# A change to a kernel

A Trainium2 kernel in Tile. Each change is traced through the code before it is run; then its result is given, and at the end why.

## The inputs

From the reference program:

~~~python
D_MODEL = 1024
BATCH = 1
SEQ = 1024
DEPTH = 1
DEC_BATCH = 1
DEC_SEQ = 256
PAST_LEN = 128
D_CONV = D_MODEL
CONV_WIDTH = 3
D_MLSTM = D_MODEL
N_MLSTM_HEADS = 4
HEAD_DIM = D_MLSTM // N_MLSTM_HEADS
CHUNK = 128
N_GATE_SLOTS = 4
D_IN = 4 * D_CONV + 5 * D_MLSTM + N_GATE_SLOTS * N_MLSTM_HEADS + 2 * D_MODEL
EPS = 1e-6
NEG_BIG = -1e30
kernel_name = "hybrid_conv_mlstm_bidir_encoder"
_drawn_inputs = setup_inputs
def setup_inputs(seed: int = 0) -> dict:
    key = jax.random.key(seed)
    ks = jax.random.split(key, 20)
    f32 = jnp.float32
    D = D_MODEL
    nrm = lambda k, shape, s: jax.random.normal(k, shape, f32) * s
    forget_base = 3.0 + jnp.linspace(0.0, 3.0, N_MLSTM_HEADS, dtype=f32)
    b_gates = jnp.stack([
        nrm(ks[0], (DEPTH, N_MLSTM_HEADS), 0.1),
        forget_base + nrm(ks[1], (DEPTH, N_MLSTM_HEADS), 0.1),
        nrm(ks[2], (DEPTH, N_MLSTM_HEADS), 0.1),
        forget_base + nrm(ks[3], (DEPTH, N_MLSTM_HEADS), 0.1),
    ], axis=1)
    return {
        "x_prompt": nrm(ks[4], (BATCH, SEQ, D), 1.0),
        "x_sample": nrm(ks[5], (DEC_BATCH, DEC_SEQ, D), 1.0),
        "c_prompt": nrm(ks[6], (BATCH, D), 1.0),
        "c_sample": nrm(ks[7], (DEC_BATCH, D), 1.0),
        "w_ada": nrm(ks[8], (DEPTH, D, 3 * D), 0.1 * D ** -0.5),
        "b_ada": nrm(ks[9], (DEPTH, 3 * D), 0.02),
        "norm_g": 1.0 + nrm(ks[10], (DEPTH, D), 0.02),
        "w_in": nrm(ks[11], (DEPTH, D, D_IN), D ** -0.5),
        "b_gates": b_gates,
        "conv_w": nrm(ks[12], (DEPTH, CONV_WIDTH, D_CONV), CONV_WIDTH ** -0.5),
        "conv_b": nrm(ks[13], (DEPTH, D_CONV), 0.02),
        "mh_norm_g": 1.0 + nrm(ks[14], (DEPTH, D_MLSTM), 0.02),
        "w_proj_conv": nrm(ks[15], (DEPTH, D_CONV, D), D_CONV ** -0.5),
        "w_proj_mlstm": nrm(ks[16], (DEPTH, D_MLSTM, D), D_MLSTM ** -0.5),
        "w_out": nrm(ks[17], (DEPTH, D, D), D ** -0.5),
        "final_norm_g": 1.0 + nrm(ks[18], (D,), 0.02),
    }
def setup_inputs(seed=0):
    import zlib
    import numpy as np
    out = dict(_drawn_inputs(seed))
    spreads = {}
    factors = {'b_ada': 6.929,
     'norm_g': 8.0,
     'b_gates': 4.101,
     'conv_b': 172.109,
     'mh_norm_g': 200.0,
     'w_proj_mlstm': 3.117,
     'final_norm_g': 22.149}
    for name, (base, spread) in spreads.items():
        noise = np.random.default_rng([zlib.crc32(name.encode()), seed]).standard_normal(out[name].shape)
        drawn = base * np.exp(spread * noise) if base else spread * noise
        out[name] = jnp.asarray(drawn.astype(out[name].dtype))
    for name, factor in factors.items():
        out[name] = (out[name] * factor).astype(out[name].dtype)
    return out
~~~

## The kernel

This version passes the check below. Parts that the changes do not touch are left out, as marked.

~~~python
from contextlib import ExitStack
from itertools import chain
import concourse.bass as bass
import concourse.tile as tile
from concourse import mybir
from concourse.masks import make_identity
from concourse._compat import with_exitstack
F32 = mybir.dt.float32
F32R = mybir.dt.float32r
AF = mybir.ActivationFunctionType
ALU = mybir.AluOpType
DRAM = bass.MemoryType.DRAM
PSUM = bass.MemoryType.PSUM
P = 128
D = 1024
KT = D // P
T0, T1 = 1024, 256
T = T0 + T1
NH = 4
HD = 256
NC = T // P
# ... lines 22 to 26 left out
TH2 = T // 2
TQ = T // 4
SEQS = [(0, 8), (8, 2)]
CB, CC, CX, CZ, CQ, CK, CV, CO, CMZ, CGP, CGM = (
# ... lines 31 to 40 left out
):
    nc = tc.nc
    V, A, G, PE = nc.vector, nc.scalar, nc.gpsimd, nc.tensor
    dma = nc.sync.dma_start
# ... lines 45 to 48 left out
    win = w_in[0].rearrange("(k p) n -> p k n", p=P)
    wada = w_ada[0].rearrange("(k p) n -> p k n", p=P)
# ... lines 51 to 53 left out
    const = ctx.enter_context(tc.tile_pool(name="const", bufs=1))
    dram = ctx.enter_context(tc.tile_pool(name="dram", bufs=1, space=DRAM))
    pstack = ctx.enter_context(ExitStack())
    misc = [pstack.enter_context(tc.tile_pool(name="psA", bufs=2, space=PSUM))]
    def misc_tile():
        return misc[0].tile([P, 512], F32, tag="misc", name="misc")
    a_dr = dram.tile([P, P], F32, name="a_dr")
    zc_dr = dram.tile([D, T], F32, name="zc_dr")
    gb_dr = dram.tile([2, D], F32, name="gb_dr")
    yc_dr = [dram.tile([D, T], F32, name="yc_dr" + part) for part in "HL"]
    kn_dr = [dram.tile([T, D], F32, name="kn_dr" + part) for part in "HL"]
    ex_dr = dram.tile([NH * NC // 2, P, 4 * P], F32, name="ex_dr")
    ym_dr = dram.tile([D, T], F32, name="ym_dr")
    og_dr = dram.tile([D, T], F32, name="og_dr")
    th_dr = dram.tile([2 * D, T], F32, name="th_dr")
    qT_dr = dram.tile([D, T], F32, name="qT_dr")
    kT_dr = dram.tile([D, T], F32, name="kT_dr")
    v_dr = dram.tile([T, D], F32, name="v_dr")
    ident = const.tile([P, P], F32, name="ident")
    make_identity(nc, ident[:])
    masks = const.tile([P, 2, P], F32, name="masks")
    G.memset(masks[:], 0.0)
    G.affine_select(out=masks[:, 0, :], in_=masks[:, 0, :], pattern=[[-1, P]], compare_op=ALU.is_ge,
                    fill=NEG, base=0, channel_multiplier=1)
    G.affine_select(out=masks[:, 1, :], in_=masks[:, 1, :], pattern=[[1, P]], compare_op=ALU.is_ge,
                    fill=NEG, base=0, channel_multiplier=-1)
    ones = const.tile([P, P], F32, name="ones")
# ... lines 81 to 83 left out
    RC, RNG, RMH, RCW, RCB, RSH, NR = 0, 16, 24, 32, 56, 64, 80
# ... lines 85 to 93 left out
    cols = const.tile([P, P], F32, name="cols")
# ... lines 95 to 99 left out
    V.tensor_scalar(out=mhq[:], in0=cols[:, RMH:RMH + 8], scalar1=0.25, scalar2=None, op0=ALU.mult)
    cwh = const.tile([P, 32], F32, name="cwh")
    V.tensor_scalar(out=cwh[:], in0=cols[:, RCW:RCW + 32], scalar1=0.5, scalar2=None, op0=ALU.mult)
    gcol = const.tile([P, 4, 2, NH, NC], F32, name="gcol")
    decay = const.tile([P, 2, NH, NC], F32, name="decay")
    HC = NH * NC
# ... lines 106 to 113 left out
        V.tensor_tensor(out=t[:], in0=r[:], in1=r[:], op=ALU.mult)
        V.tensor_tensor(out=t[:], in0=t[:], in1=v, op=ALU.mult)
        V.tensor_scalar(out=t[:], in0=t[:], scalar1=-0.5, scalar2=1.5, op0=ALU.mult, op1=ALU.add)
        V.tensor_tensor(out=out, in0=t[:], in1=r[:], op=ALU.mult)
    def load_pair(pool, src, ca, cb, bufs):
        raws = []
        for j in range(2):
            raw = pool.tile([P, 4, 2 * P], F32, tag="raw", bufs=bufs, name="raw")
            if cb == ca + P:
                dma(raw[:], src[:, 4 * j:4 * j + 4, ca:ca + 2 * P])
            else:
                dma(raw[:, :, 0:P], src[:, 4 * j:4 * j + 4, ca:ca + P])
                dma(raw[:, :, P:2 * P], src[:, 4 * j:4 * j + 4, cb:cb + P])
            raws.append(raw)
        return raws
    def split_w(pool, src, eng, shape=(P, 4, P)):
        wh = pool.tile(list(shape), F32R, tag="wh", name="wh")
        wl = pool.tile(list(shape), F32R, tag="wl", name="wl")
        A.copy(wh[:], src)
        eng.tensor_tensor(out=wl[:], in0=src, in1=fp(wh[:]), op=ALU.subtract)
        return wh, wl
# ... lines 135 to 139 left out
    wp = wstack.enter_context(tc.tile_pool(name="wp", bufs=4))
# ... lines 141 to 145 left out
    b11, b22, b12, b21 = ([half() for _ in range(4)] for _ in range(4))
    sstack = ctx.enter_context(ExitStack())
    psX = pstack.enter_context(tc.tile_pool(name="psX", bufs=1, space=PSUM))
    def acc2():
        return psX.tile([P, 2, 512], F32, tag="acc", bufs=3, name="accx")
    lo_, hi_ = slice(0, TH2), slice(TH2, T)
# ... lines 152 to 154 left out
    xs = xsstack.enter_context(tc.tile_pool(name="xs", bufs=2))
    hand = ctx.enter_context(ExitStack())
    hand.enter_context(tc.manual_schedule(engines={e.engine for e in (V, A, G, PE, nc.sync)}))
    was, xin = [], []
    def load_x(c):
        xin.append(xs.tile([P, D], F32, tag="xin", bufs=9, name="xin"))
        dma(xin[c][:], x_rows(c))
    def load_a(n):
        raw = wp.tile([P, KT, P], F32, tag="raw", bufs=3, name="raw")
# ... lines 164 to 179 left out
        V.tensor_scalar(out=ssq[:, s], in0=ssq[:, s], scalar1=1.0 / D, scalar2=EPS, op0=ALU.mult, op1=ALU.add)
# ... lines 181 to 209 left out
    V.tensor_tensor(out=cst[:, :, 2:4], in0=cv_, in1=fp(cst[:, :, 0:2]), op=ALU.subtract)
# ... lines 211 to 215 left out
    def ada(kt):
        split = [kt < 7, True]
        parts = [None, None]
        for h in range(2):
            if split[h]:
                hs = slice(h * D, (h + 1) * D)
# ... lines 222 to 246 left out
    w0 = split_a(0)
# ... lines 248 to 259 left out
    bias = cols[:, RSH:RSH + 16].rearrange("p (h k) -> p h k", h=2).unsqueeze(3).to_broadcast([P, 2, KT, 2])
    V.tensor_tensor(out=modT[:], in0=pmc[:, :, :, 0, :], in1=bias, op=ALU.add)
    V.tensor_tensor(out=modT[:], in0=pmc[:, :, :, 1, :], in1=modT[:], op=ALU.add)
    V.scalar_tensor_tensor(out=s1[:], in0=modT[:, 1], scalar=1.0,
                           in1=cols[:, RNG:RNG + 8].unsqueeze(2).to_broadcast([P, KT, 2]), op0=ALU.add, op1=ALU.mult)
    V.tensor_copy(shf[:], modT[:, 0])
    adstack.close()
    hstack = ctx.enter_context(ExitStack())
    hp = hstack.enter_context(tc.tile_pool(name="hp", bufs=1, side="right"))
    B = {(0, 0): quarter(hp, "b00"), (1, 0): quarter(hp, "b10"), (1, 1): quarter(hp, "b11")}
    def product(w, mv):
        acc = acc2()
        wh, wl = w
        for k in range(4):
            mh, ml = MOV[mv, 0](k), MOV[mv, 1](k)
            for n, (st_, m_) in enumerate(((wh, mh), (wh, ml), (wl, mh))):
                for q in range(2):
                    PE.matmul(acc[:, q, 0:TQ], st_[:, k, :], m_[:, q * TQ:(q + 1) * TQ],
                              start=k == 0 and n == 0, stop=k == 3 and n == 2)
        return acc[:, :, 0:TQ]
    def two(ap):
        return ap.rearrange("p (q t) -> p q t", q=2)
# ... lines 282 to 330 stand in the diff
        V.scalar_tensor_tensor(out=out, in0=th, scalar=1.0, in1=x, op0=ALU.add, op1=ALU.mult)
    def keep(t):
        pass
# ... lines 334 to 415 stand in the diff
                                    op=ALU.subtract)
# ... lines 417 to 442 stand in the diff
                for k in range(4):
                    for n in range(2):
                        m = MOV[mv, n](k)
                        for q in range(2):
                            PE.matmul(acc[0:32, q, 0:TQ], gw[:, k0 + k, :], m[:, q * TQ:(q + 1) * TQ],
                                      start=i + k + n == 0, stop=i == len(terms) - 1 and k == 3 and n == 1)
# ... lines 449 to 462 stand in the diff
            for t, kind_ in ((f, 1), (i_, 0)):
                o = t[:, d].rearrange("p (h c) -> p h c", c=NC)
                V.tensor_copy(o, pgv[:, 0, kind_, d])
                V.tensor_tensor(out=o, in0=pgv[:, 1, kind_, d], in1=o, op=ALU.add)
        yield
        V.scalar_tensor_tensor(out=e[:], in0=f[:], scalar=-1.0, in1=f[:], op0=ALU.mult, op1=ALU.min)
        A.activation(e[:], e[:], AF.Exp, bias=zero[:, 0:1], scale=1.0)
        V.tensor_scalar(out=s[:], in0=e[:], scalar1=2.0, scalar2=None, op0=ALU.add)
        V.reciprocal(s[:], s[:])
        V.tensor_tensor(out=s[:], in0=s[:], in1=e[:], op=ALU.mult)
        V.tensor_tensor(out=z[:], in0=s[:], in1=s[:], op=ALU.mult)
        V.tensor_scalar(out=q[:], in0=z[:], scalar1=1.0 / 15.0, scalar2=None, op0=ALU.mult)
        for k in (13, 11, 9, 7, 5, 3):
            V.scalar_tensor_tensor(out=q[:], in0=q[:], scalar=1.0 / k, in1=z[:], op0=ALU.add, op1=ALU.mult)
        V.scalar_tensor_tensor(out=q[:], in0=q[:], scalar=1.0, in1=s[:], op0=ALU.add, op1=ALU.mult)
        V.tensor_scalar(out=f[:], in0=f[:], scalar1=0.0, scalar2=None, op0=ALU.min)
        V.scalar_tensor_tensor(out=f[:], in0=q[:], scalar=-2.0, in1=f[:], op0=ALU.mult, op1=ALU.add)
        yield
        tri = gt.tile([P, 2, P], F32, name="tri")
        for d in range(2):
            V.tensor_scalar(out=tri[:, d, :], in0=masks[:, 1 - d, :], scalar1=0.0, scalar2=None, op0=ALU.is_ge)
# ... lines 484 to 493 stand in the diff
        V.memset(ac[:], 0.0)
        acv = ac[:].rearrange("p (d x) -> p d x", d=2)[:, :, 0:HC]
# ... lines 496 to 501 stand in the diff
        cm = gt.tile([P, P], F32, name="cm")
        V.tensor_tensor_scan(out=cm[0:64, :], data0=ar[0:64, :], data1=ar[0:64, :], initial=-3e38,
# ... lines 504 to 514 stand in the diff
        st2 = gt.tile([1, 2, 2, HC], F32, name="st2")
        amr = gt.tile([1, 2, HC], F32, name="amr")
        V.tensor_copy(amr[:], pm_[0:1, 0:P].rearrange("p (d x) -> p d x", d=2)[:, :, 0:HC])
        sm = gt.tile([1, 2, HC], F32, name="sm")
        V.tensor_tensor(out=sm[:], in0=amr[:], in1=bl[:], op=ALU.add)
        d0 = gt.tile([1, 2, HC], F32, name="d0")
        d1 = gt.tile([1, 2, HC], F32, name="d1")
        V.memset(d0[:], NEG)
        V.memset(d1[:], 0.0)
        def hc(t, d):
            return t[:, d].rearrange("p (h c) -> p h c", c=NC)
        for (c0, n) in SEQS:
            for dst, src in ((d0, bl), (d1, sm)):
                V.tensor_copy(hc(dst, 0)[:, :, c0 + 1:c0 + n], hc(src, 0)[:, :, c0:c0 + n - 1])
                V.tensor_copy(hc(dst, 1)[:, :, c0:c0 + n - 1], hc(src, 1)[:, :, c0 + 1:c0 + n])
        V.tensor_tensor_scan(out=st2[:, 0, 0, :], data0=d0[:, 0, :], data1=d1[:, 0, :], initial=0.0,
                             op0=ALU.add, op1=ALU.max)
        V.tensor_tensor_scan(out=st2[:, 0, 1, ::-1], data0=d0[:, 1, ::-1], data1=d1[:, 1, ::-1], initial=0.0,
                             op0=ALU.add, op1=ALU.max)
# ... lines 534 to 539 stand in the diff
        V.tensor_tensor(out=Gm[:], in0=pc[:, 0:P].rearrange("p (d x) -> p d x", d=2)[:, :, 0:HC], in1=mg[:, 0],
                        op=ALU.max)
        def kind(k):
            return gcol[:, k].rearrange("p d h c -> p d (h c)")
        V.tensor_scalar(out=kind(0), in0=Gm[:], scalar1=-1.0, scalar2=None, op0=ALU.mult)
        V.tensor_tensor(out=kind(1), in0=mg[:, 0], in1=Gm[:], op=ALU.subtract)
        V.tensor_tensor(out=kind(2), in0=b[:], in1=Gm[:], op=ALU.add)
        V.tensor_tensor(out=kind(3), in0=acv, in1=mg[:, 1], op=ALU.subtract)
        dv = decay[:].rearrange("p d h c -> p d (h c)")
        V.tensor_tensor(out=dv, in0=mg[:, 0], in1=mg[:, 1], op=ALU.subtract)
        for t, sc in ((kind(1), 1.0), (kind(2), -1.0), (kind(3), 1.0), (dv, 1.0)):
            A.activation(t, t, AF.Exp, bias=zero[:, 0:1], scale=sc)
# ... lines 552 to 597 stand in the diff
        eng.tensor_tensor(out=pair[1], in0=src, in1=fp(pair[0]), op=ALU.subtract)
    def sub(out, a, b, eng, op=ALU.subtract):
        eng.tensor_tensor(out=out, in0=a, in1=b, op=op)
    MOV = {}
    for part in range(2):
        MOV["b11", part] = lambda k, part=part: B[0, 0][part][:, k, :]
        MOV["b21", part] = lambda k, part=part: B[1, 0][part][:, k, :]
        MOV["b22", part] = lambda k, part=part: B[1, 1][part][:, k, :]
        MOV["t2", part] = lambda k, part=part: t2t[part][:, k, :]
        MOV["t3", part] = lambda k, part=part: t3t[part][:, k, :]
        MOV["t1", part] = lambda k, part=part: t1t[k][part][:]
        MOV["t4", part] = lambda k, part=part: t4t[k][part][:]
    with tc.tile_pool(name="r1", bufs=8, side="right") as ring[0]:
        def fill(n, ps):
            o = qtile()[:]
            V.tensor_tensor(out=two(o), in0=ps, in1=two(pre[n]), op=ALU.add)
            save(n, lo_)(o)
# ... lines 615 to 621 left out
        fills.extend(load_a(n) for n in (2, 4, 6))
# ... lines 623 to 634 left out
        pre, p1s = {}, {}
# ... lines 636 to 640 left out
        w1 = split_a(1)
# ... lines 642 to 649 left out
        for i in range(4):
            high(part(B[1, 0], i), b21[i][:])
            low(part(B[1, 0], i), b21[i][:], (G, V)[i % 2])
        corner_1(2, w1)
        corner_1_out(2)
        x2, x3, x1, x4 = b11, b22, b12, b21
        ps = {}
        for i in range(5):
            if i < 4:
                for k, act in ((4 + i, True), (i, False)):
                    px = [misc_tile(), misc_tile()] if i % 2 == 0 and act else [(w := acc2())[:, 0, :], w[:, 1, :]]
                    px = [turn(cs, k, p) for cs, p in zip((G2, G3), px)]
                    for smp, cs in enumerate((G2, G3)):
                        affine(place(cs, k), px[smp], k, smp, act)
            if i:
                high(part(B[1, 1], i - 1), b22[i - 1][:])
                low(part(B[1, 1], i - 1), b22[i - 1][:], V)
        xsstack.close()
        sp = sstack.enter_context(tc.tile_pool(name="sp", bufs=1))
# ... lines 669 to 676 stand in the diff
        for i in range(4):
            sub(x3[i][:], b22[i][:], b12[i][:], V)
            sub(x1[i][:], b12[i][:], b11[i][:], G)
        for i in range(5):
            if i < 4:
                sub(x2[i][:], x3[i][:], b11[i][:], V, ALU.add)
                high(part(t2t, i), x2[i][:])
            if i:
                low(part(t2t, i - 1), x2[i - 1][:], V)
            if i == 1:
# ... lines 687 to 693 stand in the diff
        for i in range(4):
            high(part(t3t, i), x3[i][:])
            low(part(t3t, i), x3[i][:], V)
            if i == 3:
                corner_1_out(6)
        fill(4, ps[4])
        ps[6] = product(w3[1], "b21")
        t1t, t4t = ([(half(F32R), half(F32R)) for _ in range(4)] for _ in range(2))
        def pair(t):
            return t[0][:], t[1][:]
        for i in range(4):
            high(pair(t1t[i]), x1[i][:])
            low(pair(t1t[i]), x1[i][:], G)
            sub(x4[i][:], b21[i][:], x2[i][:], V)
        fill(6, ps[6])
# ... lines 709 to 747 stand in the diff
    pstack.close()
    bstack = ctx.enter_context(ExitStack())
    misc[0] = bstack.enter_context(tc.tile_pool(name="psB", bufs=3, space=PSUM))
    psM = bstack.enter_context(tc.tile_pool(name="psM", bufs=1, space=PSUM))
    def acc_tile():
        return psM.tile([P, 512], F32, tag="acc", bufs=2, name="acc")
    yp = ctx.enter_context(tc.tile_pool(name="yp", bufs=8, side="right"))
    mstack = ctx.enter_context(ExitStack())
    qkv = mstack.enter_context(tc.tile_pool(name="qkv", bufs=1))
    qcbs = [qkv.tile([P, NC - 2, HD + 2], F32, name=f"qcb{i}") for i in range(2)]
    Cbuf = [qkv.tile([P, 2, HD + 2], F32, name=f"C{d}") for d in range(2)]
    ssqms, rstms = ([qkv.tile([P, NC], F32, name=f"{nm}{i}") for i in range(2)] for nm in ("ssqm", "rstm"))
    kTs, vNs, qTs = [None, None], [None, None], [None, None]
    for i in (1, 0):
        kTs[i] = qkv.tile([P, 2, T], F32, name=f"kT{i}")
        vNs[i] = qkv.tile([P, NC, HD + 2], F32, name=f"vN{i}")
# ... lines 764 to 769 left out
    def load_head(h, what):
        i, hs = h % 2, slice(h * HD, (h + 1) * HD)
# ... lines 772 to 781 left out
    mp_ = mstack.enter_context(tc.tile_pool(name="ml", bufs=2))
    def split(pool, src, tag, shape, bufs=2, leng=V):
        H = pool.tile(shape, F32R, tag=tag + "H", bufs=bufs, name=tag + "H")
# ... lines 785 to 788 left out
    class Sweep:
        def __init__(self, h, d):
            self.h, self.d = h, d
            self.kT, self.vN, self.qT = (x[h % 2] for x in (kTs, vNs, qTs))
            if d:
                self.todo = [c for c0, n in SEQS for c in range(c0 + n - 1, c0, -1)]
            else:
                self.todo = [c for c0, n in SEQS for c in range(c0, c0 + n - 1)]
            self.ahead = [self.prep(self.todo.pop(0))]
# ... lines 798 to 842 left out
    def forward(h):
        vN, kT, qT, qcb, ssqm = (x[h % 2] for x in (vNs, kTs, qTs, qcbs, ssqms))
        sw = Sweep(h, 0)
        def chunk_pair(c0, n, g):
            abc = abcs.pop(0)
# ... lines 848 to 881 left out
            def tail2(j):
                c = g + j
                pv = misc_tile()
# ... lines 885 to 899 left out
        def load_abc(g):
            abc = mp_.tile([P, 2, 2, P], F32, tag="abc", name="abc")
# ... lines 902 to 906 left out
        for (c0, n) in SEQS:
            for g in range(c0, c0 + n, 2):
                it, k = chunk_pair(c0, n, g), 0
# ... lines 910 to 925 left out
    def mlstm_out(h, tbs):
        vN, ssqm, rstm = (x[h % 2] for x in (vNs, ssqms, rstms))
        c0, c1 = tbs[0][0] // P, (tbs[-1][0] + tbs[-1][1]) // P
        sv, rv = ssqm[:, c0:c1], rstm[:, c0:c1]
        V.tensor_scalar(out=sv, in0=sv, scalar1=1.0 / HD, scalar2=EPS, op0=ALU.mult, op1=ALU.add)
# ... lines 931 to 933 left out
        for (t0, tn) in tbs:
            for db in range(2):
                mh = mhq[:, 2 * h + db:2 * h + db + 1]
                r0 = h * HD + db * P
# ... lines 938 to 946 left out
    def load_y(src, t0):
        v = src[:].rearrange("(k p) t -> p k t", p=P)
        res = []
        for k in range(0, KT, 2):
            yH, yL = (yp.tile([P, 2, TH2], F32R, tag="y", name="y") for _ in range(2))
            raw = yr.tile([P, 2, TH2], F32, tag="yraw", name="yraw")
# ... lines 953 to 972 left out
    def zc_units():
        for (t0, tn) in HBS:
            y = []
            for k in range(0, KT, 2):
                y.append(tuple(yp.tile([P, 2, TH2], F32R, tag="y", name="y") for _ in range(2)))
                for t, src in zip(y[-1], yc_dr):
                    dma(fp(t[:]), src[:].rearrange("(k p) t -> p k t", p=P)[:, k:k + 2, t0:t0 + tn])
            for n, q, acc in proj_y(wpc, y, acc_tile):
                if q == 0:
                    th = yp.tile([P, TH2], F32, tag="th", bufs=2, name="th")
# ... lines 983 to 989 left out
    def drain(it):
        for _ in it:
            pass
    yr = mstack.enter_context(tc.tile_pool(name="yr", bufs=1, side="right"))
# ... lines 994 to 998 left out
    for k, _ in enumerate(backward(0)):
        for _ in range(BACK[k]):
            next(fill, None)
    out = iter(())
    for h in range(NH):
        last = h + 1 == NH
        back = iter(())
        for k, _ in enumerate(forward(h)):
# ... lines 1007 to 1037 left out
    yr = ctx.enter_context(tc.tile_pool(name="yr2", bufs=1))
    def acc_d():
        return psD.tile([P, 512], F32, tag="acc", name="accd")
    def merge(t0, y, mH, mL):
        for n, q, acc in proj_y(wpm, y, acc_d):
            if q == 0:
                th = yp.tile([P, TH2], F32, tag="th", bufs=2, name="th")
# ... lines 1045 to 1107 left out
                raw = wp.tile([P, 4, 2 * P], F32, tag="raw", bufs=3, name="raw")
# ... lines 1109 to 1151 left out
    arrays, args = {}, []
# ... lines 1153 to 1163 left out
~~~

## The check

Each version is built for the chip and then run in the instruction-level simulator with its race detector on. The run must end, and the outputs must be finite and agree with the reference within bounds. A version can fail by a data race, a semaphore race, a deadlock, NaN or inf, wrong values, a read of memory that it has not written, or a refusal by the build. The simulator fills memory that was never written with NaN and refuses most reads of bytes that still belong to an earlier tile. Tile gives a tile its slot at its first write; tiles of one tag take their slots in the order in which the code first writes them, while other ready work may be reordered; a deadlock over slots is found when the kernel is built.

## Change 1, to the kernel above

~~~diff
--- before.py
+++ after.py
@@ -282,49 +282,119 @@
     ring = [None]
     def qtile():
         return ring[0].tile([P, TH2], F32, tag="q", name="q")
-    def corner(w1, w2):
-        p1 = qtile()[:]
-        A.copy(two(p1), product(w1, "b11"))
-        return p1, product(w2, "b21")
-    def strassen(ca, cb, o11, o21, o12, o22, pre=None):
-        r0, r1 = load_pair(wp, win, ca, cb, 3)
-        a11, a21 = r0[:, :, 0:P], r0[:, :, P:2 * P]
-        a12, a22 = r1[:, :, 0:P], r1[:, :, P:2 * P]
-        def comb(x, y, op):
+    class Strassen:
+        def __init__(self, ca, cb, o11, o21, o12, o22, pre=None):
+            self.cols, self.o, self.p1 = (ca, cb), (o11, o21, o12, o22), pre
+            self.raw = [None, None]
+            jobs = [(self.w_11, "b11", self.e_11), (self.w_12, "b21", self.e_12), (self.w_t2, "t2", self.e_t2),
+                    (self.w_t3, "t3", self.e_t3), (self.w_t1, "t1", self.e_t1), (self.w_22, "t4", self.e_t4),
+                    (self.w_b22, "b22", self.e_b22)]
+            self.jobs = jobs if pre is None else jobs[2:]
+        def load(self, j):
+            ca, cb = self.cols
+            raw = wp.tile([P, 4, 2 * P], F32, tag="raw", bufs=3, name="raw")
+            if cb == ca + P:
+                dma(raw[:], win[:, 4 * j:4 * j + 4, ca:ca + 2 * P])
+            else:
+                dma(raw[:, :, 0:P], win[:, 4 * j:4 * j + 4, ca:ca + P])
+                dma(raw[:, :, P:2 * P], win[:, 4 * j:4 * j + 4, cb:cb + P])
+            self.raw[j] = raw
+        def block(self, i, j):
+            return self.raw[j][:, :, (i - 1) * P:i * P]
+        @staticmethod
+        def comb(x, y, op=ALU.subtract):
             t = cp.tile([P, 4, P], F32, tag="comb", name="comb")
             V.tensor_tensor(out=t[:], in0=x, in1=y, op=op)
             return t[:]
+        def w_11(self):
+            return split_w(wp, self.block(1, 0), G)
+        def w_12(self):
+            return split_w(wp, self.block(1, 1), G)
+        def w_t2(self):
+            self.c1 = self.comb(self.block(2, 0), self.block(2, 1), ALU.add)
+            self.c2 = self.comb(self.c1, self.block(1, 0))
+            return split_w(wp, self.c2, G)
+        def w_t3(self):
+            return split_w(wp, self.comb(self.block(1, 0), self.block(2, 0)), G)
+        def w_t1(self):
+            return split_w(wp, self.c1, G)
+        def w_22(self):
+            return split_w(wp, self.block(2, 1), G)
+        def w_b22(self):
+            return split_w(wp, self.comb(self.block(1, 1), self.c2), G)
+        @staticmethod
         def plus(ps, t, dst=None):
             if dst is None:
                 dst = qtile()[:]
             V.tensor_tensor(out=two(dst), in0=ps, in1=two(t), op=ALU.add)
             return dst
-        def out(o, ps, t, spent=False):
-            o[1](plus(ps, t, t if spent and o[0] is None else o[0]))
-        yield
-        if pre is None:
-            w1 = split_w(wp, a11, G)
-            w2 = split_w(wp, a12, G)
-        c1 = comb(a21, a22, ALU.add)
-        c2 = comb(c1, a11, ALU.subtract)
-        if pre is not None:
-            w2 = split_w(wp, c2, G)
-        c3 = comb(a11, a21, ALU.subtract)
-        yield
-        if pre is None:
-            p1, s11 = corner(w1, w2)
-            o11[1](plus(s11, p1, o11[0]))
-            w2 = split_w(wp, c2, G)
-        else:
-            p1 = pre
-        u2 = plus(product(w2, "t2"), p1, p1)
-        u3 = plus(product(split_w(wp, c3, G), "t3"), u2)
-        p5 = product(split_w(wp, c1, G), "t1")
-        out(o22, p5, u3)
-        plus(p5, u2, u2)
-        out(o21, product(split_w(wp, a22, G), "t4"), u3, True)
-        c4 = comb(a12, c2, ALU.subtract)
-        out(o12, product(split_w(wp, c4, G), "b22"), u2, True)
+        def out(self, i, ps, t, spent=False):
+            dst, then = self.o[i]
+            if dst is not None:
+                dst = dst()
+            then(self.plus(ps, t, t if spent and dst is None else dst))
+        def e_11(self, ps):
+            self.p1 = qtile()[:]
+            A.copy(two(self.p1), ps)
+        def e_12(self, ps):
+            self.out(0, ps, self.p1)
+        def e_t2(self, ps):
+            self.u2 = self.plus(ps, self.p1, self.p1)
+        def e_t3(self, ps):
+            self.u3 = self.plus(ps, self.u2)
+        def e_t1(self, ps):
+            self.out(3, ps, self.u3)
+            self.plus(ps, self.u2, self.u2)
+        def e_t4(self, ps):
+            self.out(1, ps, self.u3, True)
+        def e_b22(self, ps):
+            self.out(2, ps, self.u2, True)
+    todo, made, loads, conv_pool = [], {}, {}, [None]
+    deferred, stores = {}, []
+    at = [0]
+    pend = []
+    turns = []
+    def defer(f, n=1):
+        deferred.setdefault(at[0] + n, []).append(f)
+    def store(*args):
+        stores.append((at[0], args))
+    def flush_stores(now):
+        while stores and stores[0][0] < now:
+            dma(*stores.pop(0)[1])
+    def add(st, begun=False):
+        k = len(todo)
+        if not begun and k:
+            n = len(add.last.jobs)
+            loads.setdefault(k - n, []).append(lambda: st.load(0))
+            loads.setdefault(k - n + (2 if n == 7 else 1), []).append(lambda: st.load(1))
+        todo.extend(st.jobs)
+        add.last = st
+    def take_up():
+        if pend:
+            e, acc = pend.pop()
+            e(acc)
+    def run(until, side=()):
+        while at[0] < until:
+            p = at[0]
+            flush_stores(p)
+            for f in loads.pop(p, ()):
+                f()
+            acc = product(made.pop(p), todo[p][1])
+            turn_one(p)
+            for f in deferred.pop(p, ()):
+                f()
+            take_up()
+            if p + 2 < len(todo):
+                made[p + 2] = todo[p + 2][0]()
+            pend.append((todo[p][2], acc))
+            for it in side:
+                next(it, None)
+            at[0] += 1
+    def settle():
+        take_up()
+        for f in deferred.pop(at[0], ()):
+            f()
+        flush_stores(at[0] + 1)
     def tanh_half(out, in_):
         A.activation(out, in_, AF.Tanh, bias=zero[:, 0:1], scale=0.5)
     def times_1p(out, th, x):
@@ -334,82 +404,102 @@
     def save(r, sl):
         def f(t):
             tanh_half(t, t)
-            dma(th_dr[r * P:(r + 1) * P, sl], t)
+            store(th_dr[r * P:(r + 1) * P, sl], t)
         return f
     def gate_pair(n, pre=None):
-        yield from strassen(CGM + n * P, CGM + (n + 1) * P,
-                            (None, save(n, lo_)), (None, save(n + 1, lo_)),
-                            (None, save(n, hi_)), (None, save(n + 1, hi_)), pre)
+        return Strassen(CGM + n * P, CGM + (n + 1) * P,
+                        (None, save(n, lo_)), (None, save(n + 1, lo_)),
+                        (None, save(n, hi_)), (None, save(n + 1, hi_)), pre)
     def og_pair(n):
         to = {}
-        def first(sl):
+        def first(t):
+            tanh_half(t, t)
+            to["o"] = t
+        def second(t):
+            th = qtile()[:]
+            tanh_half(th, t)
+            def f():
+                times_1p(th, th, t)
+                times_1p(to["o"], to["o"], th)
+                store(og_dr[n * P:(n + 1) * P, lo_], to["o"])
+            defer(f)
+        def hi_first(t):
+            tanh_half(t, t)
+            def f():
+                times_1p(t, t, to["z"])
+                store(og_dr[n * P:(n + 1) * P, hi_], t)
+            defer(f)
+        def hi_second(t):
+            th = qtile()[:]
+            tanh_half(th, t)
+            to["z"] = th
+            defer(lambda: times_1p(th, th, t))
+        return Strassen(CO + n * P, CMZ + n * P, (None, first), (None, second), (None, hi_first), (None, hi_second))
+    def conv_pairs(j, ab):
+        to = {}
+        w0, w1, w2, wb = (cwh[:, 8 * k + j:8 * k + j + 1] for k in range(4))
+        def u_(sl):
+            if "u" not in to:
+                to["u"] = ab[0].tile([P, T], F32, tag="u", name="u")
+            return to["u"][:, sl]
+        def mul_u(sl):
             def f(t):
-                tanh_half(t, t)
-                to[sl.start] = t
+                G.tensor_tensor(out=u_(sl), in0=u_(sl), in1=t, op=ALU.mult)
             return f
-        def second(sl):
+        def conv(step):
+            u = to["u"]
+            if step == 0:
+                to["cv"] = cv = ab[0].tile([P, T], F32, tag="cv", name="cv")
+                V.tensor_scalar(out=cv[:], in0=u[:], scalar1=w1, scalar2=wb, op0=ALU.mult, op1=ALU.add)
+            cv = to["cv"]
+            for lo, hi in ((0, T0), (T0, T)):
+                if step == 0:
+                    V.scalar_tensor_tensor(out=cv[:, lo + 1:hi], in0=u[:, lo:hi - 1], scalar=w0, in1=cv[:, lo + 1:hi],
+                                           op0=ALU.mult, op1=ALU.add)
+                else:
+                    V.scalar_tensor_tensor(out=cv[:, lo:hi - 1], in0=u[:, lo + 1:hi], scalar=w2, in1=cv[:, lo:hi - 1],
+                                           op0=ALU.mult, op1=ALU.add)
+        def mul_u_hi(t):
+            mul_u(hi_)(t)
+            defer(lambda: conv(0), 1)
+            defer(lambda: conv(1), 2)
+        def silu(sl):
             def f(t):
                 th = qtile()[:]
                 tanh_half(th, t)
-                times_1p(th, th, t)
-                t = to[sl.start]
-                times_1p(t, t, th)
-                dma(og_dr[n * P:(n + 1) * P, sl], t)
+                def g():
+                    times_1p(th, th, t)
+                    G.tensor_tensor(out=to["cv"][:, sl], in0=to["cv"][:, sl], in1=th, op=ALU.mult)
+                defer(g)
             return f
-        def hi_first(t):
-            tanh_half(t, t)
-            th = to["z"]
-            times_1p(t, t, th)
-            dma(og_dr[n * P:(n + 1) * P, hi_], t)
-        def hi_second(t):
-            th = qtile()[:]
-            tanh_half(th, t)
-            times_1p(th, th, t)
-            to["z"] = th
-        yield from strassen(CO + n * P, CMZ + n * P, (None, first(lo_)), (None, second(lo_)),
-                            (None, hi_first), (None, hi_second))
-    def conv_pairs(j, ab):
-        u = ab.tile([P, T], F32, tag="u", name="u")
-        cv = ab.tile([P, T], F32, tag="cv", name="cv")
-        w0, w1, w2, wb = (cwh[:, 8 * k + j:8 * k + j + 1] for k in range(4))
-        def mul_into(dst):
-            return lambda t: G.tensor_tensor(out=dst, in0=dst, in1=t, op=ALU.mult)
-        yield from strassen(CC + j * P, CX + j * P, (u[:, lo_], keep), (None, mul_into(u[:, lo_])),
-                            (None, mul_into(u[:, hi_])), (u[:, hi_], keep))
-        V.tensor_scalar(out=cv[:], in0=u[:], scalar1=w1, scalar2=wb, op0=ALU.mult, op1=ALU.add)
-        for lo, hi in ((0, T0), (T0, T)):
-            V.scalar_tensor_tensor(out=cv[:, lo + 1:hi], in0=u[:, lo:hi - 1], scalar=w0, in1=cv[:, lo + 1:hi],
-                                   op0=ALU.mult, op1=ALU.add)
-            V.scalar_tensor_tensor(out=cv[:, lo:hi - 1], in0=u[:, lo + 1:hi], scalar=w2, in1=cv[:, lo:hi - 1],
-                                   op0=ALU.mult, op1=ALU.add)
-        def silu_into(dst):
+        def mul_cv(sl):
             def f(t):
-                th = qtile()[:]
-                tanh_half(th, t)
-                times_1p(th, th, t)
-                G.tensor_tensor(out=dst, in0=dst, in1=th, op=ALU.mult)
+                u, cv = to["u"], to["cv"]
+                G.tensor_tensor(out=cv[:, sl], in0=cv[:, sl], in1=t, op=ALU.mult)
+                def g():
+                    A.copy(u[:, sl].bitcast(F32R), cv[:, sl])
+                    G.tensor_tensor(out=cv[:, sl].bitcast(F32R), in0=cv[:, sl], in1=u[:, sl], op=ALU.subtract)
+                    for dst, x in zip(yc_dr, (u, cv)):
+                        store(dst[j * P:(j + 1) * P, sl], x[:, sl])
+                defer(g)
             return f
-        yield from strassen(CZ + j * P, CB + j * P,
-                            (None, silu_into(cv[:, lo_])), (None, mul_into(cv[:, lo_])),
-                            (None, silu_into(cv[:, hi_])), (None, mul_into(cv[:, hi_])))
-        for sl in (lo_, hi_):
-            A.copy(u[:, sl].bitcast(F32R), cv[:, sl])
-            G.tensor_tensor(out=cv[:, sl].bitcast(F32R), in0=cv[:, sl], in1=u[:, sl], op=ALU.subtract)
-            for dst, t in zip(yc_dr, (u, cv)):
-                dma(dst[j * P:(j + 1) * P, sl], t[:, sl])
-    turns = []
-    def by_tokens(dst, l, r0, t):
-        dma(dst[l * TH2:(l + 1) * TH2, r0:r0 + P].rearrange("(c p) d -> p c d", p=P),
-            t[:].rearrange("p (c d) -> p c d", d=P))
-    def turn_values():
-        while turns:
-            key, t, r0, l = turns.pop(0)
+        return (Strassen(CC + j * P, CX + j * P, (lambda: u_(lo_), keep), (None, mul_u(lo_)), (None, mul_u_hi),
+                         (lambda: u_(hi_), keep)),
+                Strassen(CZ + j * P, CB + j * P, (None, silu(lo_)), (None, mul_cv(lo_)), (None, mul_cv(hi_)),
+                         (None, silu(hi_))))
+    def turn_one(p):
+        if not turns or turns[0][0] >= p:
+            return
+        _, key, t, r0, l = turns.pop(0)
+        pvs = []
+        for j0, jn in ((0, 3), (3, 2)):
+            pvs.append(misc_tile())
+            for j in range(jn):
+                PE.transpose(pvs[-1][:, j * P:(j + 1) * P], t[:, (j0 + j) * P:(j0 + j + 1) * P], ident[:])
+        def f():
             vt = [qtile() for _ in range(1 + key)]
-            for j0, jn in ((0, 3), (3, 2)):
+            for (j0, jn), pv in zip(((0, 3), (3, 2)), pvs):
                 js = slice(j0 * P, (j0 + jn) * P)
-                pv = misc_tile()
-                for j in range(jn):
-                    PE.transpose(pv[:, j * P:(j + 1) * P], t[:, (j0 + j) * P:(j0 + j + 1) * P], ident[:])
                 if key:
                     A.copy(vt[0][:, js].bitcast(F32R), pv[:, :jn * P])
                     V.tensor_tensor(out=vt[1][:, js].bitcast(F32R), in0=pv[:, :jn * P], in1=vt[0][:, js],
@@ -417,26 +507,30 @@
                 else:
                     A.copy(vt[0][:, js], pv[:, :jn * P])
             for dst, o in zip(kn_dr if key else (v_dr,), vt):
-                by_tokens(dst, l, r0, o)
+                store(dst[l * TH2:(l + 1) * TH2, r0:r0 + P].rearrange("(c p) d -> p c d", p=P),
+                      o[:].rearrange("p (c d) -> p c d", d=P))
+        defer(f)
     def head_pair(col, dst, h):
-        def store(b, l):
+        def result(b, l):
             r0 = h * HD + b * P
             def f(t):
-                turn_values()
                 if col != CQ:
-                    turns.append((col == CK, t, r0, l))
+                    turns.append((at[0], col == CK, t, r0, l))
                 if dst is not None:
-                    dma(dst[r0:r0 + P, l * TH2:(l + 1) * TH2], t)
+                    store(dst[r0:r0 + P, l * TH2:(l + 1) * TH2], t)
             return None, f
-        yield from strassen(col + h * HD, col + h * HD + P, store(0, 0), store(1, 0), store(0, 1), store(1, 1))
+        return Strassen(col + h * HD, col + h * HD + P, result(0, 0), result(1, 0), result(0, 1), result(1, 1))
     def head_pairs(hs):
-        return (head_pair(col, dst, h) for h in hs for col, dst in ((CK, kT_dr), (CV, None), (CQ, qT_dr)))
+        return [head_pair(col, dst, h) for h in hs for col, dst in ((CK, kT_dr), (CV, None), (CQ, qT_dr))]
     def gates(gt):
         graw = gt.tile([P, KT, 16], F32, name="graw")
         dma(graw[:], win[:, :, CGP:CGP + 16])
+        for _ in range(3):
+            yield
         gw = gt.tile([P, KT, 32], F32R, name="gw")
         V.tensor_copy(gw[:, :, 0:16], graw[:])
         V.tensor_tensor(out=gw[:, :, 16:32], in0=graw[:], in1=fp(gw[:, :, 0:16]), op=ALU.subtract)
+        yield
         def gate_product(*terms):
             acc = acc2()
             for i, (k0, mv) in enumerate(terms):
@@ -449,14 +543,18 @@
             return acc[0:32, :, 0:TQ]
         gb = qtile()[0:32, :]
         A.activation(two(gb), gate_product((0, "b11")), AF.Identity, bias=b32[:, 0:1], scale=1.0)
+        yield
         gr = [qtile()[0:32, :] for _ in range(2)]
         V.tensor_tensor(out=two(gr[0]), in0=gate_product((4, "b21")), in1=two(gb), op=ALU.add)
+        yield
         V.tensor_tensor(out=two(gr[1]), in0=gate_product((0, "t1"), (4, "b22")), in1=two(gb), op=ALU.add)
         def small(nm):
             return gt.tile([P, 2, HC], F32, name=nm)
+        yield
         pg = misc_tile()
         for c in range(NC):
             PE.transpose(pg[:, c * 32:(c + 1) * 32], gr[c // 5][:, c % 5 * P:(c % 5 + 1) * P], ident[0:32, 0:32])
+        yield
         pgv = pg[:, 0:NC * 32].rearrange("p (c x d s h) -> p x s d h c", x=2, d=2, s=2, h=NH)
         f, i_, e, s, z, q = (small(nm) for nm in ("gf", "gi", "ge", "gs", "gz", "gq"))
         for d in range(2):
@@ -484,10 +582,11 @@
         pb = misc_tile()
         for d in range(2):
             PE.matmul(pb[:, d * HC:(d + 1) * HC], tri[:, d, :], f[:, d, :], start=True, stop=True)
+        pl = misc_tile()
+        PE.matmul(pl[0:1, 0:2 * HC], ones[:, 0:1], f[:].rearrange("p d x -> p (d x)"), start=True, stop=True)
+        yield
         b = small("gb")
         V.tensor_copy(b[:].rearrange("p d x -> p (d x)"), pb[:, 0:2 * HC])
-        pl = misc_tile()
-        PE.matmul(pl[0:1, 0:2 * HC], ones[:, 0:1], f[:].rearrange("p d x -> p (d x)"), start=True, stop=True)
         bl = gt.tile([1, 2, HC], F32, name="bl")
         V.tensor_copy(bl[:].rearrange("p d x -> p (d x)"), pl[0:1, 0:2 * HC])
         ac = gt.tile([P, P], F32, name="ac")
@@ -496,6 +595,7 @@
         V.tensor_tensor(out=acv, in0=i_[:], in1=b[:], op=ALU.subtract)
         pa = misc_tile()
         PE.transpose(pa[:, 0:P], ac[:], ident[:])
+        yield
         ar = gt.tile([P, P], F32, name="ar")
         V.tensor_copy(ar[:], pa[:, 0:P])
         dma(a_dr[:], ar[:])
@@ -504,11 +604,12 @@
                              op0=ALU.max, op1=ALU.max)
         V.tensor_tensor_scan(out=cm[64:P, ::-1], data0=ar[64:P, ::-1], data1=ar[64:P, ::-1], initial=-3e38,
                              op0=ALU.max, op1=ALU.max)
-        pc = misc_tile()
-        PE.transpose(pc[:, 0:P], cm[:], ident[:])
         am = gt.tile([P, 1], F32, name="am")
         V.tensor_copy(am[0:64, :], cm[0:64, P - 1:P])
         V.tensor_copy(am[64:P, :], cm[64:P, 0:1])
+        yield
+        pc = misc_tile()
+        PE.transpose(pc[:, 0:P], cm[:], ident[:])
         pm_ = misc_tile()
         PE.transpose(pm_[0:1, 0:P], am[:], ident[:])
         yield
@@ -534,6 +635,7 @@
         V.tensor_tensor(out=st2[:, 1], in0=st2[:, 0], in1=amr[:], op=ALU.max)
         pbc = misc_tile()
         PE.matmul(pbc[:, 0:4 * HC], ones[0:1, :], st2[:].rearrange("p a d x -> p (a d x)"), start=True, stop=True)
+        yield
         mg = gt.tile([P, 2, 2, HC], F32, name="mg")
         V.tensor_copy(mg[:].rearrange("p a d x -> p (a d x)"), pbc[:, 0:4 * HC])
         Gm = small("gG")
@@ -552,46 +654,48 @@
         V.tensor_scalar(out=kind(3), in0=kind(3), scalar1=KSC, scalar2=None, op0=ALU.mult)
         yield
     a_rows = a_dr[:].rearrange("(d x) t -> d x t", d=2)
-    def weights(pool):
-        def third(n):
+    def thirds(pool):
+        for n in range(4):
             ns = slice(2 * D + n * 256, 2 * D + (n + 1) * 256)
             acc = pool.tile([P, 2, 256], F32, tag="acc", bufs=1, name="gacc")
-            for j in range(4):
+            G.memset(acc[:], 0.0)
+            for s in range(2):
+                dma(acc[0:1, s], b_ada[0:1, ns])
+            for k in range(0, KT, 2):
                 raw = pool.tile([P, 2, 256], F32, tag="wg", bufs=1, name="wg")
-                dma(raw[:], wada[:, 2 * j:2 * j + 2, ns])
-                for k in range(2):
+                dma(raw[:], wada[:, k:k + 2, ns])
+                yield
+                for i in range(2):
                     for s in range(2):
-                        cc = cols[:, 8 * s + 2 * j + k:8 * s + 2 * j + k + 1]
-                        if j + k == 0:
-                            V.tensor_scalar(out=acc[:, s], in0=raw[:, k], scalar1=cc, scalar2=None, op0=ALU.mult)
-                        else:
-                            V.scalar_tensor_tensor(out=acc[:, s], in0=raw[:, k], scalar=cc, in1=acc[:, s],
-                                                   op0=ALU.mult, op1=ALU.add)
-                yield
-            bg = pool.tile([1, 2, 256], F32, tag="bg", bufs=1, name="bg")
-            for s in range(2):
-                dma(bg[:, s], b_ada[0:1, ns])
+                        V.scalar_tensor_tensor(out=acc[:, s], in0=raw[:, i], scalar=cols[:, 8 * s + k + i:8 * s + k + i + 1],
+                                               in1=acc[:, s], op0=ALU.mult, op1=ALU.add)
+            yield
             pg = misc_tile()
             PE.matmul(pg[0:1, :], ones[:, 0:1], acc[:].rearrange("p s n -> p (s n)"), start=True, stop=True)
-            bgv = bg[:].rearrange("p s n -> p (s n)")
-            V.tensor_tensor(out=bgv, in0=pg[0:1, :], in1=bgv, op=ALU.add)
-            V.tensor_scalar(out=bgv, in0=bgv, scalar1=0.5, scalar2=None, op0=ALU.mult)
+            yield
+            V.tensor_scalar(out=acc[0:1].rearrange("p s n -> p (s n)"), in0=pg[0:1, :], scalar1=0.5, scalar2=None,
+                            op0=ALU.mult)
             for s in range(2):
-                dma(gb_dr[s:s + 1, n * 256:(n + 1) * 256], bg[:, s])
+                store(gb_dr[s:s + 1, n * 256:(n + 1) * 256], acc[0:1, s])
             yield
-        thirds = chain.from_iterable(map(third, range(4)))
-        for x in range(0, NH * NC, 2):
-            abc = pool.tile([P, 2, 2, P], F32, tag="abc", bufs=2, name="abc")
-            dma(abc[:], a_rows[:, x:x + 2, :].partition_broadcast(P))
-            G.tensor_tensor(out=abc[:], in0=abc[:], in1=masks[:].unsqueeze(2).to_broadcast([P, 2, 2, P]), op=ALU.add)
-            gx = gcol[:, 0].rearrange("p d h c -> p d (h c)")
-            for d in range(2):
-                for j in range(2):
-                    A.activation(abc[:, d, j, :], abc[:, d, j, :], AF.Exp, bias=gx[:, d, x + j:x + j + 1], scale=1.0)
-            dma(ex_dr[x // 2], abc[:].rearrange("p d j s -> p (d j s)"))
-            next(thirds, None)
-            yield
-        for _ in thirds:
+    def weights(pool):
+        gx = gcol[:, 0].rearrange("p d h c -> p d (h c)")
+        tiles, n = [], NH * NC // 2
+        for i in range(n + 2):
+            if i > 1:
+                abc = tiles[i - 2]
+                for d in range(2):
+                    for j in range(2):
+                        A.activation(abc[:, d, j, :], abc[:, d, j, :], AF.Exp,
+                                     bias=gx[:, d, 2 * i - 4 + j:2 * i - 3 + j], scale=1.0)
+                store(ex_dr[i - 2], abc[:].rearrange("p d j s -> p (d j s)"))
+            if 0 < i <= n:
+                abc = tiles[i - 1]
+                G.tensor_tensor(out=abc[:], in0=abc[:], in1=masks[:].unsqueeze(2).to_broadcast([P, 2, 2, P]),
+                                op=ALU.add)
+            if i < n:
+                tiles.append(pool.tile([P, 2, 2, P], F32, tag="abc", bufs=3, name="abc"))
+                dma(tiles[i][:], a_rows[:, 2 * i:2 * i + 2, :].partition_broadcast(P))
             yield
     def put(pair, src, eng):
         A.copy(pair[0], src)
@@ -669,8 +773,9 @@
         t2t, t3t = quarter(sp, "t2"), quarter(sp, "t3")
         ps = {}
         ps[0] = product(w0[1], "b21")
-        first = gate_pair(0, pre[0])
-        next(first)
+        add(gate_pair(0, pre[0]), True)
+        for j in range(2):
+            add.last.load(j)
         w2 = split_a(2)
         ps[2] = product(w1[1], "b21")
         corner_1(4, w2)
@@ -687,7 +792,8 @@
                 w3 = split_a(3)
                 corner_1_out(4)
         fill(0, ps[0])
-        next(first)
+        for p in range(2):
+            made[p] = todo[p][0]()
         fill(2, ps[2])
         ps[4] = product(w2[1], "b21")
         corner_1(6, w3)
@@ -709,39 +815,51 @@
         for i in range(4):
             high(pair(t4t[i]), x4[i][:])
             low(pair(t4t[i]), x4[i][:], V)
-        hand.close()
-        for g in chain([first], (gate_pair(n, pre.get(n)) for n in range(2, 16, 2)), head_pairs(range(1))):
-            for _ in g:
-                pass
-        turn_values()
+        flush_stores(1)
+        for n in range(2, 16, 2):
+            add(gate_pair(n, pre.get(n)))
+        for st in head_pairs(range(1)):
+            add(st)
+        ends = [len(todo)]
+        for n in range(KT):
+            add(og_pair(n))
+            ends.append(len(todo))
+        for j in range(KT):
+            for st in conv_pairs(j, conv_pool):
+                add(st)
+        ends.append(len(todo))
+        for st in head_pairs(range(1, NH)):
+            add(st)
+        run(ends[0])
+        settle()
+        while turns:
+            at[0] += 1
+            turn_one(at[0])
+            at[0] -= 1
+            for f in deferred.pop(at[0] + 1, ()):
+                f()
+            flush_stores(at[0] + 1)
     with tc.tile_pool(name="r3", bufs=5, side="right") as ring[0]:
         with tc.tile_pool(name="gt", bufs=1, side="right") as gt:
             scalars = gates(gt)
-            next(scalars)
-            for j in range(3):
-                for _ in og_pair(j):
-                    next(scalars, None)
+            run(ends[3], [scalars])
             for _ in scalars:
                 pass
         with tc.tile_pool(name="gw", bufs=1, side="right") as gw:
-            side = weights(gw)
-            for j in range(3, KT):
-                for _ in og_pair(j):
-                    next(side, None)
-                    next(side, None)
-                next(side, None)
-            for _ in side:
-                pass
+            side = [weights(gw), thirds(gw)]
+            run(ends[8], side)
+            for it in side:
+                for _ in it:
+                    pass
+            settle()
     with tc.tile_pool(name="r2", bufs=5, side="right") as ring[0], \
-            tc.tile_pool(name="ab", bufs=1, side="right") as ab:
-        for j in range(KT):
-            for _ in conv_pairs(j, ab):
-                pass
+            tc.tile_pool(name="ab", bufs=1, side="right") as conv_pool[0]:
+        run(ends[9])
+        settle()
     with tc.tile_pool(name="r4", bufs=8, side="right") as ring[0]:
-        for g in head_pairs(range(1, NH)):
-            for _ in g:
-                pass
-        turn_values()
+        run(len(todo))
+        settle()
+    hand.close()
     sstack.close()
     xstack.close()
     hstack.close()
~~~

### Trace

1. The diff, hunk by hunk:
 - The generator `strassen` becomes class `Strassen`, with 7 jobs (5 when `pre` is given). Tags: `raw` (3 slots), `comb`, `wh`/`wl`, `q`. Scheduler lists are added: `todo`, `made`, `loads`, `deferred`, `stores`, `pend`, `turns`.
 - `save`, `og_pair`, `conv_pairs` and `head_pair` now queue their DMAs through `store`, and `og_pair` and the `silu` of `conv_pairs` defer multiplies by one step. Transposes move to `turn_one` (tag `misc`, 2 banks).
 - `gates` gets more yields. It uses `graw`, `gw`, three `q` tiles, `acc` and `misc`.
 - `weights` is split in `thirds` and a three-stage `weights` (`abc` 3 slots, `wg`, `gacc`).
 - The r1 part uses `add(...)`, `made[p]` and `run`. `hand.close()` moves behind the r4 block, so V, A, G, PE and sync keep written order through all of it.
 - The r3, r2 and r4 blocks call `run(...)` and `settle()`. Ring sizes stay 8, 5, 5, 8.

2. Step order in `run` at position p: flush stores stamped below p, loads, product p, `turn_one`, deferred for p, `take_up` (evacuation of job p-1), weights for p+2, `pend.append`, then one `next` of each side. So job k of a pair that starts at s is evacuated at s+k+1.

3. Is a weight split read before it is made? `made[0]` and `made[1]` are set before `fill(2, ...)`, and step p makes p+2. At a later pair's start s, `w_t2` or `w_11` was made at s-2, and the loads were issued while the previous pair ran. For a 5-job predecessor starting at r, the loads go at r and r+1, and the next pair's first weights are made at r+3. With 7 jobs they go at r and r+2, and are needed from r+5. The writes precede the reads.

4. Does `raw` with 3 slots block the sync queue? The next pair's `load(1)` is the fourth tile and needs the current `raw[0]` free. Its last reader is `w_t3`, which is `self.comb(self.block(1, 0), self.block(2, 0))`. In a 7-job pair that is job 3, made at s+1, and the load is at s+2. In a 5-job pair it is job 1, made at s-1, and the load is at s+1. Each release is written earlier.

5. PSUM: `acc` is 3 tiles of two banks (6), `misc` 2 more, 8 in all. Product p is written before evacuation of p-1, so two `acc` tiles are live. `gate_product` adds one between them: pending p, the gate's tile, then product p+1 makes three. The gate's tile is read at once, and p is evacuated at p+1, so this rotates without a block.

6. Ring `q` in r1 (8 slots), key pair K from s: `p1` at s+1, result 11 at s+2, turned at s+3, its two `vt` tiles at s+4 and flushed at s+5. At s+7 the live set is result 22, two `vt`, result 21 (the u3 tile) and result 12 (the u2 tile), about five. At s+8 the stores of the first `vt` pair are flushed before the next pair is written. It stays under 8.

7. Ring `q` in r3 (`bufs=5`), an og pair alone, starting at s:
 - s+1: `e_11` writes p1 (1 live).
 - s+2: `e_12` calls `self.out(0, ps, self.p1)`; `dst` is None and `spent` False, so `plus` takes a new tile, kept as `to["o"]` (2).
 - s+3: u2 is written over p1 (2).
 - s+4: `self.u3 = self.plus(ps, self.u2)` takes a new tile (3).
 - s+5: `e_t1` writes a new t (4), then `hi_second` does `th = qtile()[:]` and `tanh_half(th, t)` (5).
 - s+6: the deferred `times_1p(th, th, t)` frees t, then `second` takes a tile (5).
 - s+7: the deferred multiplies free the u3 tile and that th, and o is queued for storing. At s+8 o is flushed before the next p1.
 The peak is exactly five, so the pair alone fits with no slot over.

8. What else draws from this ring? `gates` does: `gb = qtile()[0:32, :]` and `gr = [qtile()[0:32, :] for _ in range(2)]`. A tile of 32 partitions still takes a whole slot of tag `q`. When do they land? `run(ends[3], [scalars])` starts at E = `ends[0]`, and the preceding `settle()` left `pend` empty, so the first og pair has s = E. One `next` comes at the end of each step:
 - E, E+1, E+2: `graw` and the three yields of `for _ in range(3)`.
 - E+3: `gw`.
 - E+4: `gb` is written by `A.activation(two(gb), ...)`.
 - E+5: `gr[0]`.
 - E+6: `gr[1]`, the last reader of `gb`.
 - E+7: the transposes that read both `gr`.

9. Merging the two. After E+4 the live tiles are p1/u2, o, u3, gb: four. At E+5 `take_up` runs `e_t1`: t is the fifth. Then `hi_second` makes A write `th`, a sixth tile. Can any of the five be freed without it?
 - t is read by the deferred `times_1p(th, th, t)`, which needs `th`.
 - o is last used in `second`'s deferred function at E+7, after `second`'s own `th`, later still in the tag's order.
 - u3's tile is read by that `second`, which also needs its new tile first.
 - u2's tile becomes `hi_first`'s t, whose deferred `times_1p(t, t, to["z"])` needs this very `th`.
 - gb is freed only once `V.tensor_tensor(out=two(gr[1]), ..., in1=two(gb), ...)` has run at E+6. `gr[0]` and `gr[1]` are tiles of the same tag, first written after `th`, and need slots themselves.
 Every release stands behind the sixth allocation: a closed cycle.

10. Could reordering avoid it? `hand` is still open here, so A and V run in written order. Even V running ahead would find no slot for `gr[0]`, since the first writes of a tag follow code order and all five slots are held. Nor is a leftover r1 slot of use: `ring[0]` is the r3 pool.

11. Remaining places, briefly. `thirds` and `weights` take no `q` tile. In `weights`, `tiles.append` at trip i=3 needs the slot of tile 0, whose `store` was stamped at trip 2 and flushed at the next step's start; during `run` that holds. In the tail `for it in side: for _ in it: pass` no flush occurs, but 35 steps cover the 12 trips of `weights`. `thirds` needs 24 calls, so it ends inside the run as well.

12. Weighing: the slot cycle in step 9 is certain on any schedule and is met when the kernel is built, before any value is computed. No earlier fault was found in the r1 part; the `comb` pool size is left out and is not needed for this. The forecast is a deadlock over the `q` slots in r3, at the first og pair's `hi_second`, with `gb` holding the fifth slot.

Verdict before the run: it deadlocks (chance of passing: 6 in 100).

### Result

The version deadlocked.

~~~text
DeadlockException: Deadlock detected!
Tile q_3573 (needed by I-3574, InstActivation from kernel.py::399) is waiting for a slot of tag 'q' (without tag= or offset=, a tile's tag is its name) of pool 'r3' (bufs=5); all of that tag's slots are held by q_3418, q_3454, q_3519, q_3527, q_3571.
Tile accx_3633 (needed by I-3634, InstMatmult from kernel.py::541) is waiting for a slot of tag 'acc' of pool 'psX' (bufs=3); all of that tag's slots are held by accx_3546, accx_3582, accx_3600.
If the tiles on a line above must be live at the same time, raise bufs= for their tag or give some of them another tag.
  line 1278, in kernel: with _tile.TileContext(nc) as tc:
~~~

## Trying a fix

Step 9 found it: `q_3573` is `hi_second`'s `th`, `q_3527` is `gb` and `q_3571` is `t`. `gates` must draw its three tiles where the pair leaves slots: three more yields do that. `settle` and the turn loop also miss functions deferred past their key.

~~~diff
--- before.py
+++ after.py
@@ -393,5 +393,5 @@
     def settle():
         take_up()
-        for f in deferred.pop(at[0], ()):
+        for f in chain.from_iterable(deferred.pop(k) for k in sorted(deferred)):
             f()
         flush_stores(at[0] + 1)
@@ -526,5 +526,5 @@
         graw = gt.tile([P, KT, 16], F32, name="graw")
         dma(graw[:], win[:, :, CGP:CGP + 16])
-        for _ in range(3):
+        for _ in range(6):
             yield
         gw = gt.tile([P, KT, 32], F32R, name="gw")
@@ -837,5 +837,5 @@
             turn_one(at[0])
             at[0] -= 1
-            for f in deferred.pop(at[0] + 1, ()):
+            for f in deferred.pop(at[0] + 2, ()):
                 f()
             flush_stores(at[0] + 1)
~~~

`gb` lands at E+7 beside three live tiles, `gr[0]` at E+8 and `gr[1]` at E+9 as at most the fifth; the transposes free both before E+12 needs five. No pool grows. The last `hi_first` and `mul_cv(hi_)` defer inside `settle`, which would otherwise leave them to a step after r3 or `ab` closes; both now run and store first. Left-out pool sizes and unseen code in later stages remain the risk. Chance of passing: 80 in 100.

The patched version gave wrong values.

~~~text
output 0 (1, 1024, 1024): relative error 4.658e-01 (under 2e-2 is asked for); farthest at (0, 663, 180): -53.79917907714844 for 150.79232788085938
output 1 (1, 256, 1024): relative error 7.634e-01 (under 2e-2 is asked for); farthest at (0, 198, 1016): 64.13895416259766 for -109.68612670898438
~~~

### A second try, on top of the first

The deadlock is gone; wrong values that it hid now show. Position 663 lies past `TH2` = 640, as does all of output 1, and 0.7634 × sqrt(384/1024) = 0.467, near 0.4658, which suggests errors confined to `hi_`. `Strassen` takes its results as o11, o21, o12, o22: with columns `CZ`, `CB`, o12 is Z's upper half and o22 B's. The old code gave o12 `silu_into` and o22 `mul_into`; the change gives o12 `mul_cv(hi_)` and o22 `silu(hi_)`, so SiLU falls on B. The functions must be exchanged, and as o22 is evacuated at s+5 and o12 at s+7, the split and stores must follow the SiLU multiply in `hi_`. Swapping the columns instead would only move the slip to `lo_`. The other pairs match the old order or only multiply.

~~~diff
--- before.py
+++ after.py
@@ -464,5 +464,5 @@
             defer(lambda: conv(0), 1)
             defer(lambda: conv(1), 2)
-        def silu(sl):
+        def silu(sl, last=False):
             def f(t):
                 th = qtile()[:]
@@ -471,21 +471,25 @@
                     times_1p(th, th, t)
                     G.tensor_tensor(out=to["cv"][:, sl], in0=to["cv"][:, sl], in1=th, op=ALU.mult)
+                    if last:
+                        finish(sl)
                 defer(g)
             return f
-        def mul_cv(sl):
+        def finish(sl):
+            u, cv = to["u"], to["cv"]
+            A.copy(u[:, sl].bitcast(F32R), cv[:, sl])
+            G.tensor_tensor(out=cv[:, sl].bitcast(F32R), in0=cv[:, sl], in1=u[:, sl], op=ALU.subtract)
+            for dst, x in zip(yc_dr, (u, cv)):
+                store(dst[j * P:(j + 1) * P, sl], x[:, sl])
+        def mul_cv(sl, last=True):
             def f(t):
-                u, cv = to["u"], to["cv"]
+                cv = to["cv"]
                 G.tensor_tensor(out=cv[:, sl], in0=cv[:, sl], in1=t, op=ALU.mult)
-                def g():
-                    A.copy(u[:, sl].bitcast(F32R), cv[:, sl])
-                    G.tensor_tensor(out=cv[:, sl].bitcast(F32R), in0=cv[:, sl], in1=u[:, sl], op=ALU.subtract)
-                    for dst, x in zip(yc_dr, (u, cv)):
-                        store(dst[j * P:(j + 1) * P, sl], x[:, sl])
-                defer(g)
+                if last:
+                    defer(lambda: finish(sl))
             return f
         return (Strassen(CC + j * P, CX + j * P, (lambda: u_(lo_), keep), (None, mul_u(lo_)), (None, mul_u_hi),
                          (lambda: u_(hi_), keep)),
-                Strassen(CZ + j * P, CB + j * P, (None, silu(lo_)), (None, mul_cv(lo_)), (None, mul_cv(hi_)),
-                         (None, silu(hi_))))
+                Strassen(CZ + j * P, CB + j * P, (None, silu(lo_)), (None, mul_cv(lo_)), (None, silu(hi_, True)),
+                         (None, mul_cv(hi_, False))))
     def turn_one(p):
         if not turns or turns[0][0] >= p:
~~~

B's upper half now multiplies `cv` at s+5, after both `conv` steps at s+1 and s+2; Z's SiLU multiplies at s+8 and `finish` follows, its stores flushed at s+9 before the next `u` is written. In r2 `th` at s+7 joins only the u2 tile and tiles being freed, so five slots hold. The last `finish` runs in `settle`. The error ratio speaks for a single fault; a smaller error beneath it is the remaining risk. Chance of passing: 92 in 100.

The patched version passed the check.

The runs confirm both causes: the deadlock ended with the first try, the wrong values with the second; the patched version was not run on a chip. Both faults are cured without added ordering. Given up are three steps of earlier gate work and the step between the last multiply and the split in `hi_`. The `settle` hunk was not tested alone; the turn loop's body is not reached, as `turns` is empty there.

## Why change 1 failed

The first rule is in the section on the check: a tag's slots are given at first write, in code order, so a first write that finds all slots held needs at least one holder whose release does not wait for that write or a later first write of the tag. Before the change, `next(scalars)` ran `gates` to its first yield, past the last reads of `gb` and `gr`, before the first `og_pair` wrote a tile.

The second is in the code: results are handed over by place, o11, o21, o12, o22, whatever the order of evacuation. The old call listed its functions in that order. The change listed the last two the other way round, and no dependency is broken by that, so the version with the first try's patch ran to its end and only the comparison showed it.

A third slip is in `settle`: a function deferred during its `take_up()` has a key that it did not empty. The old generators deferred no functions.

On a chip. The build stops while the instructions are being ordered, so no program exists and nothing reaches a chip.

The trace in hindsight. The forecast was right about the deadlock. Step 9 decided it, on the counts of steps 7 and 8.

Step 6 is false in "At s+8 the stores of the first `vt` pair are flushed": those were stamped s+4 and flushed at s+5; s+8 flushes the pair written at s+7. It also counts result 22 as live at s+7, but that tile's last readers, its transposes and the flush of its store, are written at s+6.

Step 9 is slightly off in "o is last used in `second`'s deferred function at E+7": that function also queues the store, and the DMA that reads o is written at E+8. This makes the release later still, so the cycle stands.

Step 11 is false in "the 12 trips of `weights`": n is 20, so 22 trips. It is also false in "`thirds` needs 24 calls": four times seven yields is 28. Both still fit in 35 steps.

Step 12 is slightly off in "with `gb` holding the fifth slot": by the count of step 9, `gb` is the fourth tile and `t` the fifth. The verdict does not turn on it.

Step 1 lists `turns` among the added lists, but the version before already had `turns = []`; this has no bearing on the verdict.

The trace compared no pair's result functions with the old call, so it missed the exchange in `conv_pairs` that the first try's run brought out. It also never tested `settle`.

To carry over. When a side generator is interleaved with a software-pipelined loop and draws on the same tag, add its live tiles step by step to the loop's own peak, and where the sum passes the number of slots, check that some holder's release does not wait for the blocked first write or a later one of that tag. When functions are passed by place, compare each place with the old call, since a deadlock can hide wrong values.
